# A change to a kernel

A Trainium2 kernel in raw Bass. Each change is traced through the code before it is run; then its result is given, and at the end why.

## The inputs

From the reference program:

~~~python
D_MODEL = 1024
BATCH = 1
SEQ = 256
DEPTH = 1
N_HEADS = 8
HEAD_DIM = 64
ATTN_WIDTH = N_HEADS * HEAD_DIM
ATTN_SCALE = HEAD_DIM ** -0.5
IDX_HEADS = 8
IDX_DIM = 64
IDX_SCALE = (IDX_HEADS ** -0.5) * (IDX_DIM ** -0.5)
TOPK_MAX = 256
Q_BLOCK = 128
CONV_CH = 512
CONV_WIDTH = 31
N_BRANCH = 2
N_BUCKETS = 32
MAX_DISTANCE = 128
N_EXPERTS = 32
TOP_K_EXPERTS = 4
D_EXPERT = 1024
SWIGLU_LIMIT = 7.0
SWIGLU_ALPHA = 1.702
PLE_DIM = 256
LN_EPS = 1e-5
DEEPNORM_ALPHA = (2 * DEPTH) ** 0.25
DEEPNORM_BETA = (8 * DEPTH) ** -0.25
IN_SPLITS = [ATTN_WIDTH, ATTN_WIDTH, ATTN_WIDTH, IDX_HEADS * IDX_DIM, IDX_DIM, IDX_HEADS,
             2 * CONV_CH, D_MODEL, D_MODEL]
IN_COLS = sum(IN_SPLITS)
kernel_name = "hybrid_dsa_conformer_moe_block"
_drawn_inputs = setup_inputs
def setup_inputs(seed: int = 0) -> dict:
    key = jax.random.key(seed)
    ks = jax.random.split(key, 26)
    f32 = jnp.float32
    def nrm(k, shape, fan_in, scale=1.0):
        return jax.random.normal(k, shape, f32) * (scale * fan_in ** -0.5)
    def small(k, shape, s=0.02):
        return jax.random.normal(k, shape, f32) * s
    L = DEPTH
    return {
        "x": jax.random.normal(ks[0], (BATCH, SEQ, D_MODEL), f32),
        "p": jax.random.normal(ks[1], (DEPTH, BATCH, SEQ, PLE_DIM), f32),
        "w_in": nrm(ks[2], (L, D_MODEL, IN_COLS), D_MODEL),
        "b_in": small(ks[3], (L, IN_COLS)),
        "w_o_attn": nrm(ks[4], (L, ATTN_WIDTH, D_MODEL), ATTN_WIDTH),
        "w_dw": nrm(ks[5], (L, CONV_WIDTH, CONV_CH), CONV_WIDTH),
        "b_dw": small(ks[6], (L, CONV_CH)),
        "conv_ln_g": 1.0 + small(ks[7], (L, CONV_CH)),
        "conv_ln_b": small(ks[8], (L, CONV_CH)),
        "w_o_conv": nrm(ks[9], (L, CONV_CH, D_MODEL), CONV_CH),
        "w_out": nrm(ks[10], (L, D_MODEL, D_MODEL), D_MODEL, DEEPNORM_BETA),
        "ln1_g": 1.0 + small(ks[11], (L, D_MODEL)),
        "ln1_b": small(ks[12], (L, D_MODEL)),
        "w_router": nrm(ks[13], (L, D_MODEL, N_EXPERTS), D_MODEL),
        "b_router": small(ks[14], (L, N_EXPERTS), 0.01),
        "w_gate_up": nrm(ks[15], (L, N_EXPERTS, D_MODEL, 2 * D_EXPERT), D_MODEL),
        "b_gate_up": small(ks[16], (L, N_EXPERTS, 2 * D_EXPERT)),
        "w_down": nrm(ks[17], (L, N_EXPERTS, D_EXPERT, D_MODEL), D_EXPERT, DEEPNORM_BETA),
        "b_down": small(ks[18], (L, N_EXPERTS, D_MODEL)),
        "w_ple_gate": nrm(ks[19], (L, D_MODEL, D_MODEL), D_MODEL),
        "w_ple_proj": nrm(ks[20], (L, PLE_DIM, D_MODEL), PLE_DIM, DEEPNORM_BETA),
        "ln2_g": 1.0 + small(ks[21], (L, D_MODEL)),
        "ln2_b": small(ks[22], (L, D_MODEL)),
        "rel_bias": small(ks[23], (N_BUCKETS, N_HEADS), 0.5),
    }
def setup_inputs(seed=0):
    import zlib
    import numpy as np
    out = dict(_drawn_inputs(seed))
    spreads = {}
    factors = {'b_dw': 3.281,
     'conv_ln_g': 4.217,
     'conv_ln_b': 4.547,
     'b_router': 3.382,
     'b_gate_up': 8.0,
     'b_down': 6.627,
     'ln2_g': 2.748,
     'ln2_b': 2.828}
    for name, (base, spread) in spreads.items():
        noise = np.random.default_rng([zlib.crc32(name.encode()), seed]).standard_normal(out[name].shape)
        drawn = base * np.exp(spread * noise) if base else spread * noise
        out[name] = __import__('jax').numpy.asarray(drawn.astype(out[name].dtype))
    for name, factor in factors.items():
        out[name] = (out[name] * factor).astype(out[name].dtype)
    return out
~~~

## The kernel

This version passes the check below. Parts that the changes do not touch are left out, as marked.

~~~python
import concourse.bass as bass
from concourse import mybir
from contextlib import ExitStack
import math
import numpy as np
D, S, P = 1024, 256, 128
NT = S // P
KD = D // P
H, HD = 8, 64
TOPK = min(256, S // 4)
IDX_SCALE = (8 ** -0.5) * (64 ** -0.5)
CW, CC = 31, 512
TAPS = 6
assert (CW - 1) % TAPS == 0
NB = 32
NE, TOPE = 32, 4
PD = 256
CAP = 64
WIDE = 2 * CAP
LIMIT, SW_ALPHA = 7.0, 1.702
EPS = 1e-5
ALPHA = 2 ** 0.25
NEG = -1.0e30
BELOW = -3.0e38
TAKEN = -3.4e38
NOT_THERE = 3.4e38
# ... lines 27 to 33 stand in the diff
NS = 12
ES = 11
SLOT = 2048
PAIR = 2 * SLOT
VK = 256 + 72
FRONT = ([("in", QI0, 256), ("in", QI0 + 256, 256), ("in", V0, VK), ("in", KI0, 0)]
         + [("in", c, 256) for c in (Q0, Q0 + 256, K0, K0 + 256, V0 + 256)]
         + [("in", c, 256) for c in (CA0, CG0, CA0 + 256, CG0 + 256)]
         + [("in", GA0 + 256 * j, 256) for j in range(4)] + [("in", GC0 + 256 * j, 256) for j in range(4)]
         + [("oa", 0, 512), ("oa", 512, 512), ("oc", 0, 512), ("oc", 512, 512)]
         + [("out", 256 * j, 256) for j in range(4)]
         )
NF = len(FRONT)
CPE = 6
TILES = ["qi"] * 4 + ["q"] * 4 + ["k"] * 4 + ["a", "a", "g", "g"] * 2 + ["ga"] * 8 + ["gc"] * 8
def rel_bucket_onehot():
    dist = (S - 1) - np.arange(S + P)
    d = np.maximum(dist, 1).astype(np.float32)
    large = 16 + (np.log(d / np.float32(16)) / np.float32(math.log(128 / 16)) * np.float32(16)).astype(np.int32)
    bucket = np.where(dist < 16, dist, np.minimum(large, NB - 1))
    return ((bucket[None, :] == np.arange(NB)[:, None]) & (dist >= 0)[None, :]).astype(np.float32)
def further_passes():
    return np.stack([np.repeat(WIDE + CAP * np.arange(NMORE), NE), np.tile(np.arange(NE), NMORE)], axis=1).astype(np.float32)
class Tally:
    def __init__(self, start=0):
        self.n = start
    def up(self, k=1):
        self.n += k
        return self.n
def program(nc, x, xT, pT, w_in, consts1, consts2, b_in, w_oa, w_oc, w_out,
            w_gu, w_dn, b_dn, w_pg, w_pp, ln2g, ln2b, relb, out, table):
    F32, I32 = mybir.dt.float32, mybir.dt.int32
    ALU, ACT, AX = mybir.AluOpType, mybir.ActivationFunctionType, mybir.AxisListType
    ctx = ExitStack()
    with ctx:
# ... lines 69 to 74 left out
        bank = [ctx.enter_context(nc.psum_tensor(f"bank{i}", [P, 512], F32)) for i in range(8)]
# ... lines 76 to 132 left out
        ident, upper, ones = view(o, P), view(o + 2 * P, P), view(o + 3 * P, P)
        o += 512
        sel_b = view(o - 512 + P, P).rearrange("p (t c) -> p t c", t=NT)
        iota_e = view(o, NE)
# ... lines 137 to 139 left out
        pass_c = view(o + 45, 2)[0:MORE, :]
        above, expert_no = pass_c[:, 0:1], pass_c[:, 1:2]
# ... lines 142 to 167 left out
        selg = view(o, 512).rearrange("p (q t h c) -> p q t h c", q=2, t=NT, h=2)
        need = view(o + 512, 1)[0:MORE, :]
        place = view(o + 513, LIST)[0:MORE, :]
# ... lines 171 to 179 left out
        more = sb("more", [1, LIST + 1], I32)
        wide = sb("wide", [1, NE], I32)
        total = [[bank[2 * t + n] for n in range(2)] for t in range(NT)]
        gate_sum, up_sum, gate_turned, up_turned = bank[4], bank[5], bank[6], bank[7]
        e_in = [sem(f"expert_slot{i}_in") for i in range(ES)]
        more_out = sem("more_out")
# ... lines 186 to 222 left out
        rank_done, list_done = sem("rank_done"), sem("list_done")
# ... lines 224 to 230 left out
        sgt_done = sem("sgt_done")
        g2_out = sem("g2_out")
# ... lines 233 to 297 left out
        for n in range(NMP + CPE):
            if n == SPARE:
                arrival.append(None)
            elif n - 1 in JOINED:
# ... lines 302 to 381 left out
        def turn_gates(pe, of, to=up_turned):
            for t in range(NT):
                mm = pe.transpose(to[:, t * P:(t + 1) * P], of[:, t].rearrange("p h c -> p (h c)"), ident)
            return mm
# ... lines 386 to 411 left out
        def swiglu(v, e, b, of_gate, of_up, gt, up, to, two, n=None):
# ... lines 413 to 421 left out
            for j in range(2):
# ... lines 423 to 427 left out
                elif two:
# ... lines 429 to 442 left out
        def last_swiglu(v, e):
# ... lines 444 to 453 left out
            for j in range(4):
                at = slice(P * j, P * j + P)
                i = nc.vector.scalar_tensor_tensor(by_bias(up[:, at], 2), by_bias(up_turned[:, at], 2), 1.0,
# ... lines 457 to 460 left out
                elif j == 3:
# ... lines 462 to 473 left out
        def one_hot(v, first):
            nc.vector.tensor_tensor(sel[:, :, :, :],
                                    iota_c[:, 0:CAP].unsqueeze(1).unsqueeze(1).to_broadcast([P, NT, 2, CAP]),
                                    slot1[:, :, bass.ds(first, 2)].unsqueeze(3).to_broadcast([P, NT, 2, CAP]),
                                    ALU.is_equal).then_inc(sel_ready, 1)
        def first_one_hot(v, t, done):
            nc.vector.tensor_tensor(sel[:, t, :, :], iota_c[:, 0:CAP].unsqueeze(1).to_broadcast([P, 2, CAP]),
                                    slot1[:, t, 0:2].unsqueeze(2).to_broadcast([P, 2, CAP]),
                                    ALU.is_equal).then_inc(done, 1)
        def gates_by_slot(v, first, n0):
            v.wait_ge(sel_ready, n0)
            for q in range(2):
                for t in range(NT):
                    nc.vector.tensor_tensor(
                        selg[:, q, t, :, :], sel[:, t, q:q + 1, :].to_broadcast([P, 2, CAP]),
                        gate[:, t, bass.ds(first + q, 1)].unsqueeze(2).to_broadcast([P, 2, CAP]),
                        ALU.mult).then_inc(selg_ready if (q, t) == (1, 1) else selg_part, 1)
        def select(v, first, n0):
            one_hot(v, first)
            gates_by_slot(v, first, n0)
        def select_second(v, e, q):
            v.wait_ge(sgt_done, e + 1)
            nc.vector.tensor_tensor(sel_b, iota_c[:, CAP:WIDE].unsqueeze(1).to_broadcast([P, NT, CAP]),
                                    slot1[:, :, bass.ds(e, 1)].to_broadcast([P, NT, CAP]),
                                    ALU.is_equal).then_inc(selb_ready, 1)
            v.wait_ge(selb_ready, 3 * e + 1)
            nc.vector.tensor_scalar(slot1[:, :, bass.ds(e, 1)], slot1[:, :, bass.ds(e, 1)], float(CAP),
                                    None, ALU.subtract).then_inc(selb_ready, 1)
            for t in range(NT):
                nc.vector.tensor_tensor(
                    selg[:, q, t, :, :], sel_b[:, t, :].unsqueeze(1).to_broadcast([P, 2, CAP]),
                    gate[:, t, bass.ds(e, 1)].unsqueeze(2).to_broadcast([P, 2, CAP]),
                    ALU.mult).then_inc(selg_part if t == 0 else selb_ready, 1)
        def xt_part(a, k, of):
            return a.activation(XT[:, k, :, :].rearrange("p q c -> p (q c)"), of[:, (k % 4) * P:(k % 4 + 1) * P], ACT.Identity,
                                bias=ln1_col[:, KD + k:KD + k + 1], scale=ln1_col[:, k:k + 1])
        def xt_out(a, n, b0=4, whole=(True, True)):
            for b in range(2):
                a.wait_ge(gath_done, (n - 2) * 2 + (b + 4))
                if not whole[b]:
                    for k in range(4 * b, 4 * b + 4):
                        i = xt_part(a, k, bank[b0 + b])
                    i.then_inc(xt_half if b == 0 else xt_ready, 1)
                    continue
# ... lines 518 to 524 stand in the diff
            @block.sync
            def _(sp):
                for i in range(2):
                    flat, at, size = chunk_at(i)
                    for part in range(4):
                        of = flat[at + part * P * size // 4:at + (part + 1) * P * size // 4]
                        sp.dma_start(wslot(i)[:, part * size // 4:(part + 1) * size // 4],
                                     of.rearrange("(p m) -> p m", p=P)).then_inc(first_in[i][part], 16)
                def early(n, piece=None):
                    load_pair(sp, n, n // CPE, n % CPE, piece)
                def into_ring(n, i, piece=None):
                    sp.wait_ge(*front_used(i + (0 if piece == 0 else 1)))
                    early(n, piece)
                for i in range(2, NF):
                    if i == 25:
                        sp.wait_ge(lg_out, 8)
                        early(7)
                    if i >= NS:
                        sp.wait_ge(*front_used(i - NS))
                    flat, at, size = chunk_at(i)
                    if size == 0:
                        continue
                    runs = flat[at:at + P * size]
                    if flat is w_in:
                        sp.dma_start(front_slot(i, size).rearrange("p (q m) -> p q m", q=4),
                                     runs.rearrange("(q p m) -> p q m", q=4, p=P)).then_inc(arrived[i % NS], 16)
                    else:
                        sp.dma_start(wslot(i)[:, 0:size], runs.rearrange("(p m) -> p m", p=P)
                                     ).then_inc(arrived[i % NS], 16)
                into_ring(0, 17)
                sp.dma_start(wpp, w_pp.rearrange("(k p) d -> p k d", p=P)).then_inc(ple_in, 16)
                into_ring(1, 19)
                early(6, 1)
                sp.wait_ge(pv_done, 8)
                early(3)
# ... lines 560 to 598 left out
                sp.wait_ge(more_out, 1)
                n_more = sp.value_load(more[0:1, LIST:LIST + 1], min_val=0, max_val=LIST)
                with sp.If(n_more > 0):
                    with sp.Fori(0, n_more) as r:
                        e = sp.value_load(more[0:1, bass.ds(r, 1)], min_val=0, max_val=NE - 1)
# ... lines 604 to 612 left out
            def _(g):
                n = Tally()
                g.memset(ident, 0.0).then_inc(consts, 1)
                g.memset(upper, 1.0).then_inc(consts, 1)
                g.memset(u_sb[:, :, 0:CW - 1], 0.0).then_inc(consts, 1)
                g.memset(ones, 1.0).then_inc(consts, 1)
# ... lines 619 to 624 left out
                g.iota(iota_e, [[1, NE]], base=0, channel_multiplier=0,
# ... lines 626 to 629 left out
                g.affine_select(out=upper, in_=upper, compare_op=ALU.is_gt, fill=0.0, base=0,
# ... lines 631 to 650 left out
            def _(pe):
# ... lines 652 to 763 left out
                pe.matmul(bank[7][:, 0:2 * NE], ones, route_sum[:, :], start=True, stop=True).then_inc(sums_done, 1)
                pe.wait_ge(probs_ready, 2)
                for g in range(0, H, 2):
# ... lines 767 to 772 left out
                    if g == 4:
                        pe.wait_ge(conv_y, 1)
                        pe.matmul(bank[7][:, 0:S], ones, ch_sum, start=True, stop=True).then_inc(mean_done, 1)
                pe.wait_ge(sq_ready, 1)
                pe.wait_ge(mean_out, 1)
                pe.matmul(bank[7][:, 0:S], ones, ch_sum, start=True, stop=True).then_inc(var_done, 1)
# ... lines 779 to 822 left out
                    mix(0, j)
                mix(1, 0)
                for j in range(4):
                    turn_res(0, j)
                mix(1, 1)
                turn_res(1, 0)
                mix(1, 2)
                route(0, range(KD))
                turn_res(1, 1)
                mix(1, 3, range(4))
                turn_res(1, 2)
                route(1, range(4))
                pe.wait_ge(mask_ready, 1)
                pe.matmul(bank[6][:, 0:NE], upper, mask[:, 0, 0:NE], start=True, stop=True).then_inc(cum_done, 1)
                mix(1, 3, range(4, KD))
                route(1, range(4, 6))
                turn_res(1, 3)
                pe.wait_ge(sel_half, 1)
                pe.matmul(bank[6][:, NE:2 * NE], ones, mask[:, 0, 0:NE], start=True, stop=False)
                pe.wait_ge(res_ready, 8)
                first_gather(pe, 0, range(2))
                route(1, range(6, KD))
                first_gather(pe, 0, range(2, KD))
                pe.wait_ge(mask_ready, 2)
                pe.matmul(bank[6][:, NE:2 * NE], upper_marked, mask[:, 1, 0:NE], start=False, stop=True).then_inc(cum_done, 1)
                for t in range(NT):
                    pe.matmul(bank[4][0:1, 0:NE], ones[:, 0:1], mask[:, t, 0:NE], start=(t == 0), stop=(t == NT - 1))
                for j in range(NMORE):
                    for t in range(NT):
                        mm = pe.matmul(bank[5][j * NE:(j + 1) * NE, 0:1], mask[:, t, 0:NE], ones[:, 0:1],
                                       start=(t == 0), stop=(t == NT - 1))
                mm.then_inc(cum_done, 1)
                pe.wait_ge(sel_ready, 1)
                first_gather(pe, 1, range(2))
                flag = pe.alloc_register("pe_two_rounds")
# ... lines 858 to 875 stand in the diff
                    if n == SPARE:
                        pe.wait_ge(spare_row_in, 32)
                        return slot_of(n)
                    i, count = arrival[n]
                    pe.wait_ge(e_in[i], count)
                    return slot_of(n)
                def use_gate_up(e, q, weights, wait_xt=False, ends=False):
                    def part(k, g, w):
                        return product(pe, (gate_sum, up_sum)[g], XT[:, k, q, :], w[:, g * 1024:(g + 1) * 1024],
                                       k == 0, k == KD - 1)
                    for k in range(KD - 2):
                        if k % 2 == 0:
                            w = weights(k // 2)
                        if wait_xt and k == 1:
# ... lines 890 to 902 stand in the diff
                        if k % 2 == 1:
                            mm.then_inc(chunk_used, 1)
# ... lines 905 to 912 stand in the diff
                        pe.wait_ge(xt_ready, 1)
                    for g in range(2):
                        if g and ends:
                            pe.wait_ge(last_up_in[0], 16)
                        mm = part(KD - 2, g, w[:, 0:SLOT])
                        if g and wait_xt:
                            mm.then_inc(piece_used, 1)
                        if g and ends:
                            turn_gate_sums(e)
                            pe.wait_ge(last_up_in[1], 16)
                        part(KD - 1, g, spare_row if wait_xt else w[:, SLOT:PAIR]).then_inc(gu_done, 1)
                def turn_gate_sums(e):
# ... lines 925 to 936 stand in the diff
                    pe.wait_ge(h_out, 6 * e + 4)
                    turn(pe, h_up, up_turned, range(2, 4)).then_inc(t_done, 5)
                def first_round(e, q, weights, ks):
                    for k in ks:
                        if k % 2 == 0:
                            pair_w = weights(k // 2)
                        w = row_of(e, k, pair_w)
                        for g, to in enumerate((gate_sum, up_sum)):
                            product(pe, to, XT[:, k, q, :], w[:, g * 1024:(g + 1) * 1024], k == 0, False)
                def by_moved_row(to, rows, w):
                    for half, of in enumerate((spare_row_moved, w[:, 1536:2048])):
                        mm = pe.matmul(to[half * CAP:(half + 1) * CAP, :], rows, of, start=False, stop=True)
                    return mm
                def use_gate_up_twice(e, q, weights, ahead):
                    for k in range(KD):
                        if k % 2 == 0:
                            pair_w = weights(k // 2)
                            if e == NE - 1 and k == KD - 2:
                                pe.wait_ge(last_up_in[0], 16)
                                pe.wait_ge(last_up_in[1], 16)
                        w = row_of(e, k, pair_w)
                        for g, to in enumerate((gate_turned, up_turned)):
                            if (e, k, g) == (0, KD - 1, 1):
                                by_moved_row(to, XT_b[:, k, :], w)
                                continue
                            mm = product(pe, to, XT_b[:, k, :], w[:, g * 1024:(g + 1) * 1024], k == 0, k == KD - 1)
                        if k >= ahead:
                            for g, to in enumerate((gate_sum, up_sum)):
                                if (e, k, g) == (0, KD - 1, 1):
                                    mm = by_moved_row(to, XT[:, k, q, :], w)
                                else:
                                    mm = product(pe, to, XT[:, k, q, :], w[:, g * 1024:(g + 1) * 1024], k == 0, k == KD - 1)
                                if k == KD - 1:
                                    mm.then_inc(gu_done, 1)
# ... lines 971 to 974 left out
                def use_down(e, weights, begins=False, ends=False):
                    pe.wait_ge(sig_in, e * 2 + 2)
                    for i in range(2):
                        w = weights(4 + i)
                        for r in range(4):
# ... lines 980 to 983 left out
                            elif i == 0 and r % 2 == 0:
# ... lines 985 to 1024 left out
                        return combine(pe, 1, first=True)
                    return rows_of(e - 1, 1 - e % 2)
                def turn_bias(to):
                    pe.wait_ge(bias_gates, 1)
                    for t in range(NT):
                        mm = pe.transpose(to[:, t * P:(t + 1) * P], gate_rows[:, t, :], ident)
                    mm.then_inc(bias_turned, 1)
                def embed(e):
                    t = EMBED.index(e)
                    if t == 0:
                        pe.wait_ge(ple_in, 32)
                    for j, to in enumerate((gate_sum, up_sum)):
                        if j:
                            pe.wait_ge(g2_out, e + 2)
                        for k in range(2):
                            mm = pe.matmul(to[:, :], pT_sb[:, k, t * P:(t + 1) * P], wpp[:, k, j * 512:(j + 1) * 512],
                                           start=(k == 0), stop=(k == 1))
                        mm.then_inc(pple_done, 1)
                def spread_gains(e):
                    b = WHOLE.index(e)
                    for j, to in enumerate((gate_sum, up_sum)):
                        if j:
                            pe.wait_ge(g2_out, e + 2)
                        for k in range(4):
                            at = j * KD + 4 * b + k
                            mm = pe.matmul(to[:, k * P:(k + 1) * P], ln1_col[:, at:at + 1].to_broadcast([P, P]), ident,
                                           start=True, stop=True)
                        mm.then_inc(gains_spread, 1)
                def embedded(e):
                    if e - 1 in EMBED:
                        pe.wait_ge(pple_out, 2 * EMBED.index(e - 1) + 2)
                    if e - 1 in WHOLE:
                        pe.wait_ge(x1_whole, 2 * WHOLE.index(e - 1) + 2)
                def one_round(e):
                    q = e % 2
# ... lines 1060 to 1071 stand in the diff
                        combine(pe, 0, ts=(0,))
# ... lines 1073 to 1079 stand in the diff
                    if e in EMBED:
                        embed(e)
# ... lines 1082 to 1090 stand in the diff
                    weights = lambda c: pair(load_no(e, c))
                    if e and q == 0:
                        turn_gates(pe, selg[:, 0]).then_inc(sgt_done, 1)
                    if e == 0:
                        first_gather(pe, 1, range(2, KD))
                        pe.wait_ge(xt_first, 1)
# ... lines 1097 to 1104 stand in the diff
                        pe.wait_ge(xt_ready, 1)
                    first_round(e, q, weights, range(2))
                    if e:
                        pe.wait_ge(rows_out, 2 * e)
                    else:
                        pe.wait_ge(bias_ready, 1)
                    pe.wait_ge(selb_ready, 3 * e + 1)
                    for k in range(KD):
                        for t in range(NT):
                            mm = pe.matmul(gate_turned[:, k * CAP:(k + 1) * CAP], x1[:, t, k * P:(k + 1) * P],
                                           sel_b[:, t, :], start=(t == 0), stop=(t == NT - 1))
                    mm.then_inc(t_done, 1)
                    first_round(e, q, weights, range(2, 4))
                    pe.wait_ge(g2_out, e + 1)
                    pe.wait_ge(h_out, 6 * e + 1)
                    use_gate_up_twice(e, q, weights, 4)
                    read_flag(pe, flag, e + 1)
                    for j, (rows, to) in enumerate(((h_gate, gate_sum), (h_up, up_sum))):
                        pe.wait_ge(h_out, 6 * e + 2 + j)
                        turn(pe, rows, to).then_inc(t_done, 1)
                    before(e).then_inc(t_done, 1)
                    for j, (rows, to) in enumerate(((h_gate_b, gate_turned), (h_up_b, up_turned))):
                        pe.wait_ge(h_out, 6 * e + 4 + j)
                        turn(pe, rows, to).then_inc(t_done, 1)
                    pe.wait_ge(t_read, 2 * e + 1)
                    pe.wait_ge(selb_ready, 3 * e + 3)
                    for t in range(NT):
                        mm = pe.transpose(gate_sum[:, t * P:(t + 1) * P],
                                          selg[:, q, t].rearrange("p h c -> p (h c)"), ident)
                    mm.then_inc(t_done, 1)
                    if q == 1 and e < NE - 1:
                        pe.wait_ge(h_out, 6 * e + 6)
                        next_gather(e)
                    use_down_twice(e, weights)
                    pe.wait_ge(rows_out, 2 * e + 1)
                    pe.wait_ge(h_out, 6 * e + 6)
                    combine(pe, 1 - q, rows=rows_b).then_inc(d_done, 1)
                    if q == 0:
                        turn_gates(pe, selg[:, 1]).then_inc(sgt_done, 1)
# ... lines 1144 to 1186 left out
                n_more = pe.value_load(more[0:1, LIST:LIST + 1], min_val=0, max_val=LIST)
                rows_of(NE - 1, 1)
                with pe.Fori(0, n_more) as r:
# ... lines 1190 to 1198 left out
                    turn_gates(pe, selg[:, 0]).then_inc(sgt_done, 1)
                    pe.wait_ge(xt_ready, r + (NE // 2 + 1))
                    use_gate_up(e, 0, weights)
                    for j, (rows, to) in enumerate(((h_gate, gate_turned), (h_up, up_turned))):
                        pe.wait_ge(h_out, e * 6 + (2 + 2 * j))
                        if j:
                            pe.wait_ge(g2_out, e + 1)
# ... lines 1206 to 1215 left out
            def _(a):
# ... lines 1217 to 1301 left out
                root(1)
                a.wait_ge(late_in, 32)
                a.wait_ge(gath_done, 1)
                xt_part(a, 1, first_bank(1)).then_inc(xt_half, 2)
                a.wait_ge(rl_shift, 2)
                a.activation(rl[:, :, :], rl[:, :, :], ACT.Exp).then_inc(rl_exp, 1)
                for j in range(1, 3):
                    a.wait_ge(gath_done, j + 1)
                    for k in ((2, 3), range(4, KD))[j - 1]:
                        xt_part(a, k, first_bank(k)).then_inc(xt_half if k < KD - 1 else xt_ready, 1)
                a.activation(stats4[:, 0, 0, 0:1], epsc, ACT.Sigmoid)
                top = nc.cur_bb
                flag = a.alloc_register("act_two_rounds")
                def gates_out(e, q, of):
                    a.wait_ge(sgt_done, e + 1)
                    a.activation(G2[q], of[:, 0:S], ACT.Identity).then_inc(g2_out, 1)
                def sums_out(e):
                    a.wait_ge(gu_done, e * 2 + 1)
                    a.activation(h_gate.rearrange("p (r m) -> p r m", r=4), in_rows(gate_sum[:, :], 4), ACT.Identity).then_inc(h_out, 2)
                    a.wait_ge(gu_done, e * 2 + 2)
                    for j in range(2):
                        a.activation(h_up[:, 256 * j:256 * j + 256].rearrange("p (r m) -> p r m", r=2),
                                     in_rows(up_sum[:, :], 4)[:, 2 * j:2 * j + 2, :], ACT.Identity).then_inc(h_out, 1 + 2 * j)
                def rows_from(of, to):
                    a.activation(ysb, of[:, :], ACT.Identity).then_inc(rows_out, to)
                def next_gathered(e):
                    if e % 2 == 1 and e < NE - 1:
                        xt_out(a, e // 2 + 2, whole=[e > w for w in WHOLE])
                def bias_out(of):
                    a.wait_ge(bias_turned, 1)
                    a.activation(G2[1], of[:, 0:S], ACT.Identity).then_inc(bias_ready, 1)
                def embedded(e):
                    if e in EMBED:
                        t = EMBED.index(e)
                        for j, of in enumerate((gate_sum, up_sum)):
# ... lines 1337 to 1356 stand in the diff
                    q = e % 2
                    if q == 0:
                        gates_out(e, 0, up_turned)
                    if e == 0:
                        bias_out(gate_turned)
                    a.wait_ge(t_done, 7 * e + 1)
                    if e == 0:
                        a.wait_ge(spare_row_in, 32)
                        a.activation(spare_row_moved, spare_row[:, 1024:1536], ACT.Identity).then_inc(row_moved, 1)
                        a.wait_ge(row_moved, 1)
                    for b in range(2):
                        of = gate_turned[:, 256 * b:256 * b + 256].rearrange("p (k c) -> p k c", k=4)
                        if e > WHOLE[b]:
                            i = a.activation(XT_b[:, 4 * b:4 * b + 4, :], of, ACT.Identity)
                        else:
                            for k in range(4):
                                at = 4 * b + k
                                i = a.activation(XT_b[:, at, :], of[:, k, :], ACT.Identity,
                                                 bias=ln1_col[:, KD + at:KD + at + 1], scale=ln1_col[:, at:at + 1])
                    i.then_inc(h_out, 1)
                    for j, (rows, of) in enumerate(((h_gate, gate_sum), (h_up, up_sum))):
                        a.wait_ge(gu_done, 2 * e + 1 + j)
                        a.activation(rows.rearrange("p (r m) -> p r m", r=4), in_rows(of[:, :], 4), ACT.Identity).then_inc(h_out, 1)
                    read_flag(a, flag, e + 1)
                    a.activation(h_gate_b.rearrange("p (r m) -> p r m", r=4), in_rows(gate_turned[:, :], 4), ACT.Identity).then_inc(h_out, 1)
                    sigmoid(a, e, 0, True)
                    a.wait_ge(t_done, 7 * e + 4)
                    a.activation(h_up_b.rearrange("p (r m) -> p r m", r=4), in_rows(up_turned[:, :], 4), ACT.Identity).then_inc(h_out, 1)
                    a.wait_ge(t_done, 7 * e + 7)
                    a.activation(G2[1 - q], gate_sum[:, 0:S], ACT.Identity).then_inc(h_out, 1)
                    next_gathered(e)
                    sigmoid(a, e, 1, True)
                    a.wait_ge(d_done, 3 * e + 1)
                    a.activation(rows_b, gate_turned[:, :], ACT.Identity).then_inc(rows_out, 1)
                    a.wait_ge(d_done, 3 * e + 2)
                    rows_from(up_sum, 1)
                    if q == 0:
                        gates_out(e + 1, 1, up_turned)
# ... lines 1395 to 1403 left out
                n_more = a.value_load(more[0:1, LIST:LIST + 1], min_val=0, max_val=LIST)
                with a.Fori(0, n_more) as r:
                    e = r + NE
                    xt_out(a, r + (NE // 2 + 1))
                    gates_out(e, 0, up_turned)
# ... lines 1409 to 1433 left out
            def _(v):
# ... lines 1435 to 1509 left out
                nc.vector.scalar_tensor_tensor(upper_marked, ident, -MARK, upper, ALU.mult, ALU.add).then_inc(v_chain, 1)
# ... lines 1511 to 1606 left out
                def pick(t):
# ... lines 1608 to 1622 left out
                    nc.vector.tensor_scalar(mask[:, t, 0:NE], picked[:, t, :], TAKEN, None, ALU.is_equal
# ... lines 1624 to 1644 left out
                slots(0)
                first_one_hot(v, 0, sel_half)
                residual(1, 3)
                moments(1)
                one_over(1)
                pick(1)
                normalise(1, 0, 1)
                v.wait_ge(cum_done, 2)
                v.wait_ge(mask_ready, 2)
                nc.vector.scalar_tensor_tensor(sel[:, 1, :, :], bank[6][:, NE:NE + 2].unsqueeze(2).to_broadcast([P, 2, CAP]), 1.0 + MARK,
                                               iota_c[:, 0:CAP].unsqueeze(1).to_broadcast([P, 2, CAP]),
                                               ALU.add, ALU.is_equal).then_inc(sel_ready, 1)
                v.wait_ge(cum_done, 3)
                nc.vector.tensor_scalar(wide[:, :], bank[4][0:1, 0:NE], float(CAP), None, ALU.is_gt
                                        ).then_inc(wide_ready, 1)
                nc.vector.tensor_tensor(need, bank[5][0:MORE, 0:1], above, ALU.is_gt).then_inc(more_ready, 1)
                v.wait_ge(cum_done, 4)
                nc.vector.tensor_scalar(XT[:, 0, :, :].rearrange("p q c -> p (q c)"), first_bank(0)[:, 0:P], ln1_col[:, 0:1],
                                        ln1_col[:, KD:KD + 1], ALU.mult, ALU.add).then_inc(xt_first, 1)
                slots(1)
                normalise(1, 1, 1)
                late_shift(1)
                normalise(1, 2, 2)
                v.wait_ge(rl_exp, 1)
                nc.vector.tensor_tensor(gate[:, :, 0:NE], rl[:, :, :], mask[:, :, 0:NE], ALU.mult).then_inc(v_chain, 1)
                v.wait_ge(v_chain, c.up())
                nc.vector.tensor_reduce(rstd[:, 0:2], gate[:, :, 0:NE], AX.X, ALU.add).then_inc(v_chain, 1)
                v.wait_ge(v_chain, c.up())
                nc.vector.reciprocal(rstd[:, 0:2], rstd[:, 0:2]).then_inc(v_chain, 1)
                v.wait_ge(v_chain, c.up())
                nc.vector.tensor_tensor(gate[:, :, 0:NE], gate[:, :, 0:NE],
                                        rstd[:, 0:2].unsqueeze(2).to_broadcast([P, NT, NE]), ALU.mult
                                        ).then_inc(v_chain, 1)
                v.wait_ge(v_chain, c.up())
                v.wait_ge(sel_half, 1)
# ... lines 1680 to 1686 stand in the diff
                                      gate[:, :, 0:NE].unsqueeze(2).to_broadcast([P, NT, 2, NE])).then_inc(bias_gates, 1)
                top = nc.cur_bb
                flag = v.alloc_register("dve_two_rounds")
                def next_pair(e, turned, n):
                    if e % 2 == 1 and e < NE - 1:
                        v.wait_ge(turned, n)
# ... lines 1693 to 1699 stand in the diff
                        at = slice(512 * b, 512 * b + 512)
                        v.wait_ge(gains_spread, 2 * b + 1)
                        for t in range(NT):
                            nc.vector.tensor_tensor(x1[:, t, at], x1[:, t, at], gate_sum[:, :], ALU.mult).then_inc(x1_scaled, 1)
                        v.wait_ge(gains_spread, 2 * b + 2)
                        for t in range(NT):
                            v.wait_ge(x1_scaled, 2 * b + 1 + t)
# ... lines 1707 to 1719 stand in the diff
                        list_out()
                    select_second(v, e, e % 2)
                    read_flag(v, flag, e + 1)
                    swiglu(v, e, 0, gate_sum, up_sum, gt, up, act, True)
                    next_pair(e, t_done, 7 * e + 7)
                    swiglu(v, e, 1, gate_turned, up_turned, h_gate_b, h_up_b, act_b, True)
                    take_gains(e)
                v.wait_ge(wide_ready, 1)
                read_flag(v, flag, 0)
                v.br("dve_experts")
                for e in range(NE):
                    nc.switch_bb(f"dve_two_rounds{e}", parent=top)
                    two_rounds(e)
                    v.br(f"dve_rounds_done{e}")
                nc.switch_bb("dve_more", parent=top)
                n_more = v.value_load(more[0:1, LIST:LIST + 1], min_val=0, max_val=LIST)
                with v.Fori(0, n_more) as r:
                    e = v.value_load(more[0:1, bass.ds(r, 1)], min_val=0, max_val=NE - 1)
                    v.wait_ge(t_done, r * 7 + 7 * NE)
                    v.wait_ge(selb_ready, r * 3 + 3 * NE)
                    nc.vector.tensor_scalar(slot1[:, :, bass.ds(e, 1)], slot1[:, :, bass.ds(e, 1)], float(CAP),
                                            None, ALU.subtract).then_inc(slot_moved, 1)
                    v.wait_ge(slot_moved, r + 1)
                    select(v, e, r + (NE // 2 + 1))
                    swiglu(v, e, 0, gate_turned, up_turned, gt, up, act, False, r + NE)
                v.br("dve_last")
                nc.switch_bb("dve_experts", parent=top)
                for e in range(NE):
                    v.br_ne(flag, 0, f"dve_two_rounds{e}", f"dve_one_round{e}")
                    nc.switch_bb(f"dve_one_round{e}", parent=top)
                    one_round(e)
                    v.br(f"dve_rounds_done{e}")
                    nc.switch_bb(f"dve_rounds_done{e}", parent=top)
                v.br_ne(flag, 0, "dve_more", "dve_last")
                nc.switch_bb("dve_last", parent=top)
# ... lines 1755 to 1794 left out
def kernel(x, p, w_in, b_in, w_o_attn, w_dw, b_dw, conv_ln_g, conv_ln_b, w_o_conv, w_out, ln1_g, ln1_b,
# ... lines 1796 to 1826 left out
    given = {
# ... lines 1828 to 1830 left out
        "consts1": side_by_side(*[rows(a) for a in placed], _np.concatenate([b[KI0:WI0], b[KI0:WI0]])[:, None],
                                copied(b[WI0:WI0 + 8]), _np.concatenate([further_passes(), _np.zeros((P - MORE, 2))])),
# ... lines 1833 to 1856 left out
~~~

## The check

Each version is built for the chip and then run in the instruction-level simulator with its race detector on. The run must end, and the outputs must be finite and agree with the reference within bounds. A version can fail by a data race, a semaphore race, a deadlock, NaN or inf, wrong values, a read of memory that it has not written, or a refusal by the build. The simulator fills memory that was never written with NaN and refuses most reads of bytes that still belong to an earlier tile.

## Change 1, to the kernel above

~~~diff
--- before.py
+++ after.py
@@ -27,7 +27,6 @@
 NMORE = (S - WIDE) // CAP
 MORE = NMORE * NE
 LIST = NT * P * TOPE // CAP
-RANK = 3 * NE + LIST + 1
 MARK = 1024.0
 Q0, K0, V0, QI0 = 0, 512, 1024, 1536
 KI0, WI0, CA0, CG0, GA0, GC0, IN_COLS = 2048, 2112, 2120, 2632, 3144, 4168, 5192
@@ -518,7 +517,7 @@
                 a.activation(XT[:, 4 * b:4 * b + 4, :, :], bank[b0 + b][:, :].rearrange("p (k q c) -> p k q c", k=4, q=2),
                              ACT.Identity).then_inc(xt_half if b == 0 else xt_ready, 1)
         def read_flag(eng, flag, e):
-            if e == 1:
+            if e == 2:
                 eng.wait_ge(more_out, 1)
             eng.reg_load(flag, wide[0:1, e:e + 1] if e < NE else more[0:1, LIST:LIST + 1])
         with nc.Block() as block:
@@ -858,18 +857,16 @@
                 pe.wait_ge(wide_ready, 1)
                 read_flag(pe, flag, 0)
                 pe.wait_ge(more_ready, 1)
-                def rank_further():
-                    pe.matmul(bank[6][0:MORE, RANK:RANK + 1], upper[0:MORE, 0:MORE], need, start=True, stop=True
-                              ).then_inc(rank_done, 1)
+                pe.matmul(bank[1][0:MORE, 0:1], upper[0:MORE, 0:MORE], need, start=True, stop=True).then_inc(rank_done, 1)
                 def first_gates():
                     pe.wait_ge(selg_ready, 1)
                     turn_gates(pe, selg[:, 0]).then_inc(sgt_done, 1)
                 top = nc.cur_bb
                 def list_further():
                     pe.wait_ge(more_ready, 2)
-                    pe.matmul(bank[6][0:1, 3 * NE:3 * NE + LIST], expert_no, place, start=True, stop=True)
-                    pe.matmul(bank[6][0:1, 3 * NE + LIST:3 * NE + LIST + 1], need, ones[0:MORE, 0:1], start=True,
-                              stop=True).then_inc(list_done, 1)
+                    pe.matmul(gate_sum[0:1, 0:LIST], expert_no, place, start=True, stop=True)
+                    pe.matmul(gate_sum[0:1, LIST:LIST + 1], need, ones[0:MORE, 0:1], start=True, stop=True
+                              ).then_inc(list_done, 1)
                 def row_of(e, k, w):
                     return spare_row if (e, k) == (0, 7) else w[:, k % 2 * SLOT:(k % 2 + 1) * SLOT]
                 def pair(n):
@@ -890,13 +887,10 @@
                             first_gather(pe, 1, range(2, 4))
                         if wait_xt and k == 3:
                             first_gather(pe, 1, range(4, KD))
-                            rank_further()
                         if wait_xt and k == 0:
                             pe.wait_ge(xt_first, 1)
                         elif wait_xt:
                             pe.wait_ge(xt_half, k + 1)
-                        if wait_xt and k == 5:
-                            first_gates()
                         of = w[:, k % 2 * SLOT:(k % 2 + 1) * SLOT]
                         part(k, 0, of)
                         mm = part(k, 1, of)
@@ -905,8 +899,6 @@
                         elif wait_xt:
                             mm.then_inc(piece_used, 1)
                     if wait_xt:
-                        list_further()
-                        pe.wait_ge(g2_out, 1)
                         turn_bias(up_turned)
                     w = weights(3)
                     if wait_xt:
@@ -925,12 +917,11 @@
                     pe.wait_ge(h_out, 6 * e + 2)
                     if e:
                         pe.wait_ge(rows_out, 2 * e)
-                    else:
-                        pe.wait_ge(more_out, 1)
                     turn(pe, h_gate, gate_turned).then_inc(t_done, 2)
                 def turn_up_sums(e):
-                    pe.wait_ge(g2_out, e + 1)
-                    if e == 0:
+                    if e:
+                        pe.wait_ge(g2_out, e + 1)
+                    else:
                         pe.wait_ge(bias_ready, 1)
                     pe.wait_ge(h_out, 6 * e + 3)
                     turn(pe, h_up, up_turned, range(2))
@@ -1060,12 +1051,16 @@
                     weights = lambda c: pair(load_no(e, c))
                     if e and q == 0:
                         turn_gates(pe, selg[:, 0]).then_inc(sgt_done, 1)
+                    if e == 1:
+                        pe.wait_ge(more_out, 1)
                     embedded(e)
                     use_gate_up(e, q, weights, e == 0, e == NE - 1)
                     if e < NE - 1:
                         turn_gate_sums(e)
                         turn_up_sums(e)
                         read_flag(pe, flag, e + 1)
+                        if e == 0:
+                            list_further()
                         before(e)
                     else:
                         pe.wait_ge(rows_out, 2 * e)
@@ -1073,7 +1068,7 @@
                         turn_up_sums(e)
                         read_flag(pe, flag, e + 1)
                         combine(pe, 0, ts=(1,))
-                    if q == 0:
+                    if q == 0 and e:
                         turn_gates(pe, selg[:, 1], up_sum).then_inc(sgt_done, 1)
                     elif 1 < e < NE - 1:
                         next_gather(e)
@@ -1082,9 +1077,12 @@
                     if e in WHOLE:
                         spread_gains(e)
                     use_down(e, weights, e == 0, e == NE - 1)
+                    if e == 0:
+                        first_gates()
+                        turn_gates(pe, selg[:, 1], up_turned[:, S:2 * S]).then_inc(sgt_done, 1)
                     if e == 1:
                         next_gather(e)
-                    if q == 0:
+                    if q == 0 and e:
                         pe.wait_ge(g2_out, e + 2)
                 def two_rounds(e):
                     q = e % 2
@@ -1097,8 +1095,9 @@
                         pe.wait_ge(xt_half, 4)
                         first_gates()
                     embedded(e)
+                    if e == 1:
+                        pe.wait_ge(more_out, 1)
                     if e == 0:
-                        rank_further()
                         list_further()
                         pe.wait_ge(more_out, 1)
                         turn_bias(gate_turned)
@@ -1337,20 +1336,24 @@
                             a.wait_ge(pple_done, 2 * t + j + 1)
                             a.activation(pple[:, t, j * 512:(j + 1) * 512], of[:, :], ACT.Identity).then_inc(pple_out, 1)
                 def one_round(e):
-                    if e % 2 == 0:
-                        gates_out(e, 0, up_turned)
                     if e == 0:
                         bias_out(up_turned)
+                    elif e % 2 == 0:
+                        gates_out(e, 0, up_turned)
                     sums_out(e)
                     read_flag(a, flag, e + 1)
                     sigmoid(a, e, 0, False)
-                    if e % 2 == 0:
+                    if e and e % 2 == 0:
                         gates_out(e + 1, 1, up_sum)
                     if e > 1:
                         next_gathered(e)
                     embedded(e)
                     a.wait_ge(d_done, 3 * e + 3)
                     rows_from(gate_turned, 2)
+                    if e == 0:
+                        a.wait_ge(sgt_done, 2)
+                        gates_out(0, 0, up_turned)
+                        gates_out(1, 1, up_turned[:, S:2 * S])
                     if e == 1:
                         next_gathered(e)
                 def two_rounds(e):
@@ -1680,7 +1683,7 @@
                 gates_by_slot(v, 0, 1)
                 v.wait_ge(more_ready, 1)
                 v.wait_ge(rank_done, 1)
-                nc.vector.tensor_scalar(place, iota_e[0:MORE, 0:LIST], bank[6][0:MORE, RANK:RANK + 1], need, ALU.is_equal, ALU.mult
+                nc.vector.tensor_scalar(place, iota_e[0:MORE, 0:LIST], bank[1][0:MORE, 0:1], need, ALU.is_equal, ALU.mult
                                         ).then_inc(more_ready, 1)
                 v.wait_ge(zeroed, 1)
                 nc.vector.tensor_copy(gate_rows.rearrange("p t (h c) -> p t h c", h=2)[:, :, :, 0:NE],
@@ -1693,7 +1696,7 @@
                         select(v, e + 1, e // 2 + 2)
                 def list_out():
                     v.wait_ge(list_done, 1)
-                    nc.vector.tensor_copy(more[:, :], bank[6][0:1, 3 * NE:3 * NE + LIST + 1]).then_inc(more_out, 1)
+                    nc.vector.tensor_copy(more[:, :], gate_sum[0:1, 0:LIST + 1]).then_inc(more_out, 1)
                 def take_gains(e):
                     if e in WHOLE:
                         b = WHOLE.index(e)
@@ -1707,13 +1710,13 @@
                             nc.vector.tensor_tensor(x1[:, t, at], x1[:, t, at], up_sum[:, :], ALU.add).then_inc(x1_whole, 1)
                 def one_round(e):
                     next_pair(e, sgt_done, e + 1)
-                    if e == 0:
-                        list_out()
                     read_flag(v, flag, e + 1)
                     if e < NE - 1:
                         swiglu(v, e, 0, gate_turned, up_turned, gt, up, act, False)
                     else:
                         last_swiglu(v, e)
+                    if e == 0:
+                        list_out()
                     take_gains(e)
                 def two_rounds(e):
                     if e == 0:
~~~

### Trace

1. The hunks, in order.
- `RANK` is removed.
- `read_flag` waits for `more_out` at e == 2 instead of 1.
- The rank matmul becomes unconditional and writes `bank[1][0:MORE, 0:1]`.
- `list_further` writes `gate_sum` (bank 4) instead of bank 6.
- `use_gate_up` loses rank, gates, list and the `g2_out` wait.
- `turn_gate_sums(0)` loses `more_out`, and `turn_up_sums(0)` loses `g2_out`.
- PE `one_round`: list after `read_flag`, both gate transposes after `use_down(0)`, and a `more_out` wait at e == 1. `two_rounds` gets the same wait.
- ACT `one_round(0)`: bias first, both `gates_out` last.
- DVE: `place` reads bank 1, `list_out` reads `gate_sum` and moves after `swiglu`.

2. Sizes. NMORE = (256-128)/64 = 2, MORE = 64, LIST = 16. The rank matmul has K = 64, M = 64, N = 1, and its output is partitions 0..63 of bank 1. The list outputs are columns 0..15 and 16 of bank 4, partition 0. Both fit one bank. `more` has 17 int32 values, and `gate_sum[0:1, 0:LIST + 1]` has 17. PE writes PSUM and DVE reads one PSUM tensor, so the operands are legal. The old name `RANK` has no printed user left, and neither has `rank_further`.

3. Rank input: is `need` ready? `pe.wait_ge(more_ready, 1)` stands directly before the matmul, and DVE's write of `need` increments it. DVE then waits for `rank_done` 1 before it reads bank 1.

4. Does the rank matmul disturb an open group in bank 1? It has `start=True`. By the Trainium skill's PSUM page, that clears written-bits over the whole 2 KiB bank on quadrants 0 and 1. `first_gather(pe, 0, ...)` has opened groups that `first_gather(pe, 1, range(2, KD))` closes only later, inside expert 0. If `first_bank(4)` were bank 1, the second half would overwrite there. `first_bank` is left out. The printed lines rule out some banks. Banks 4 and 5 receive cum matmuls and expert sums while the gather is open. Bank 6 held cum values and takes a start. Whether bank 1 is one of the gather's banks is not printed. This stays a residual risk, not a finding.

5. Next writer of bank 1: `before(0)` combines into `total`, which includes bank 1. `list_further()` precedes it and waits `more_ready` 2, which the `place` instruction increments after reading bank 1. In `two_rounds(0)`, `list_further` also comes first. The write after read is ordered on both paths.

6. PE in `one_round(0)`: the k loop 0..5 runs, then `turn_bias(up_turned)` waits `bias_gates` 1. DVE reaches that after `rank_done` 1, already issued, and needs nothing from the list. ACT starts with `bias_out(up_turned)`, writes `G2[1]`, and `bias_ready` becomes 1. `sums_out(0)` follows: `h_out` goes 2, 3, 6. There is no cycle.

7. `turn_gate_sums(0)` writes bank 6 at `h_out` 2 without `more_out`. Does DVE still read bank 6? The list and rank no longer live there. `slots(1)` may read the cum columns, but it precedes the instruction that increments `bias_gates`, DVE is strict FIFO with `v_chain` waits between, and PE waited for `bias_gates`. That closes it.

8. `turn_up_sums(0)` overwrites bank 7 after `bias_ready` 1, so ACT's bias read is finished. The old gate values no longer sit there, and `g2_out` 1 was their guard. `t_done` goes 2, then 7, as before.

9. `list_further` into bank 4: ACT's read of `gate_sum` ended with `h_out` 2, and PE has waited for 4. Each of the two matmuls is a complete group, so the second start harms nothing. In `two_rounds(0)`, bank 4's earlier reader is the `wide` comparison, and `wide_ready` has been waited on. There PE waits `more_out` before `first_round` starts writing bank 4.

10. Who overwrites bank 4 before `list_out` reads it in the one-round case? DVE runs `swiglu(0)`, then waits `list_done` 1. PE runs `before(0)` into totals, then `use_down(0)`, whose output ACT takes from `gate_turned` (bank 6). Expert 1 begins with `if e == 1: pe.wait_ge(more_out, 1)` ahead of `use_gate_up`, and `two_rounds(1)` has it ahead of `first_round`. The read is guarded.

11. Could `embed(0)` or `spread_gains(0)` come between? Both write `gate_sum` and then wait `g2_out, e + 2` = 2, which now comes only after `use_down(0)`. If 0 were in `EMBED` or `WHOLE`, that would deadlock. Their values are left out. The counts show only that members are even: at odd e the count reaches just e+1. This remains open.

12. Gate transposes after `use_down(0)`: bank 7 was last read by expert 0's swiglu. `use_down` consumes `act`, which DVE makes after reading `up_turned`, so those reads are over. The internal act waits are left out but unchanged. `first_gates()` waits `selg_ready` 1 and fills columns 0..255, `sgt_done` 1. The second fills 256..511, `sgt_done` 2. Indexing a 256-wide view by t*128 gives 0..127 and 128..255, in range. Does ACT read bank 7 while PE writes the second half? `a.wait_ge(sgt_done, 2)` stands before `gates_out(0, ...)`, so there is no bank collision.

13. `G2[1]` is overwritten with gates of expert 1 while `before(0)` needs the bias version. The increment to `sgt_done` 2 comes from a matmul issued after `before(0)`, and matmuls complete in program order. Safe. `g2_out` ends at 2, the value two rounds also leave.

14. Expert 1: `turn_gate_sums(1)` waits `rows_out` 2, given by `rows_from(gate_turned, 2)`. `turn_up_sums(1)` waits `g2_out` 2, both reads of bank 7 done. `before(1)` combines expert 0 through `G2[0]` after that same wait. Two rounds at 1: `pe.wait_ge(g2_out, e + 1)` precedes the bank 7 writes and `before(1)`. DVE `next_pair(1, sgt_done, 2)` rewrites `selg` only after both transposes.

15. Does the later flag wait close a loop? `read_flag(…, 2)` on ACT in expert 1 needs `list_out`, which needs `swiglu(0)`, `sigmoid(0)` and `list_done`, all earlier. Flag 1 reads `wide`, guarded by `wide_ready`. `more` is first read after e = 2. Middle and last experts: at e = 16 the `q == 0 and e` branches give the old order, and e = 31 is untouched.

16. `place`, `need` and `expert_no` are read later than before, alongside `swiglu(0)`. Whether any view aliases them is left out; the printed addresses show `need` and `place` past `selg`, with no overlap there.

17. Weighing: no fault is established. The riskiest new access is DVE's read of `gate_sum` in `list_out`, closed by the e == 1 wait on `more_out`. The unseen `first_bank` and `EMBED`/`WHOLE` (deadlock) carry the doubt. The forecast is a pass.

Verdict before the run: it passes the check (chance of passing: 76 in 100).

### Result

The version passed the check. It also gave the right result on a Trainium2 chip.

## Why change 1 passed

A near version failed with a data race:

~~~text
PsumBankConflict: PSUM bank conflict (core 0): Activation READ(bank7) and the earlier PE WRITE(bank7) both use PSUM bank 7, partitions 0-31, and nothing orders them: the earlier instruction is PE instruction #665 and engine Activation is only synchronized with PE instructions through #663.
Prior Instruction I-1417 :  PE Matmult out=[dt.float32@bank7_set+384:[[512, 128], [1, 128]]] in=[dt.float32@arena_set+53248:[[56508, 128], [1, 128]], dt.float32@arena_set+55542:[[56508, 128], [1, 128]]] start_tensor_calc=True stop_tensor_calc=True is_transpose=True tile_size=(128, 128) tile_position=(0, 0)  update:S[sgt_done]++1
[cut]
~~~

From that version to this one:

~~~diff
--- before.py
+++ after.py
@@ -1352,4 +1352,5 @@
                     rows_from(gate_turned, 2)
                     if e == 0:
+                        a.wait_ge(sgt_done, 2)
                         gates_out(0, 0, up_turned)
                         gates_out(1, 1, up_turned[:, S:2 * S])
~~~

The easiest break is at the end of expert 0. PE issues `first_gates()`, which transposes into bank 7 columns 0..255 and makes `sgt_done` 1. It then issues `turn_gates(pe, selg[:, 1], up_turned[:, S:2 * S])`, which fills columns 256..511 and makes it 2. ACT's `gates_out(0, 0, up_turned)` itself waits only for `sgt_done` 1, so it may read bank 7 while PE is still writing the other half. `a.wait_ge(sgt_done, 2)` before it holds ACT back until both halves are finished.

The near version lacks exactly that line. Its message names PE #665, a transpose at `bank7_set+384` with `S[sgt_done]++1`: 384 = 256 + 128, the t = 1 transpose of the second half. ACT was synchronized only through #663, which fits the increment to 1. The reader is therefore likely `gates_out(0, 0, up_turned)`, because `gates_out(1, 1, ...)` waits for 2.

The deciding rule stands in both the message and the Trainium skill's PSUM page: two engines may not use one bank and quadrant together, even at disjoint columns. MATMULs complete in program order, so count 2 covers all four transposes.

The trace in hindsight. The forecast was right. Step 12 decided it: it asked whether ACT reads bank 7 during the second transpose and closed that with `a.wait_ge(sgt_done, 2)`, the line whose absence failed the near version. Step 17 ranked the `gate_sum` read as riskier; steps 9 and 10 close that one soundly. Steps 4, 11 and 16 rested on left-out lines: `first_bank`, the members of `EMBED` and `WHOLE`, and aliasing views. The pass settles them for the path that was run: the rank matmul in bank 1 spoiled no value there, no wait on `g2_out` 2 hung expert 0, and no alias caused a fault. Which branches the later experts took is not shown.

To carry over. When two PE transposes are moved to fill different halves of one PSUM bank, check that the first read by another engine waits for the count of the last write into that bank, not only for the half it reads, or that the last write waits for that read.
